# A change to a kernel

A Trainium2 kernel in raw Bass. Each change is traced through the code before it is run; then its result is given, and at the end why.

## The inputs

From the reference program:

~~~python
D_MODEL = 1024
BATCH = 1
SEQ = 1024
DEPTH = 1
DEC_BATCH = 1
DEC_SEQ = 64
PAST_LEN = 128
CHUNK = 64
D_CONV = D_MODEL
CONV_W = 31
D_GMLP = D_MODEL
GMLP_CHUNK = 128
GMLP_GROUPS = 8
GMLP_GW = D_GMLP // GMLP_GROUPS
N_HEADS = 8
HEAD_DIM = 128
N_KV = 2
GQA_G = N_HEADS // N_KV
IDX_HEADS = 8
IDX_DIM = 64
TOPK_MAX = 256
Q_BLOCK = 128
D_FF = 4 * D_MODEL
N_BRANCH = 3
EPS = 1e-6
IN_SPLIT = (2 * D_CONV, 2 * D_GMLP, N_HEADS * HEAD_DIM, N_KV * HEAD_DIM, N_KV * HEAD_DIM,
            IDX_HEADS * IDX_DIM, IDX_DIM, IDX_HEADS, N_BRANCH * D_MODEL)
IN_COLS = 2 * D_CONV + 2 * D_GMLP + N_HEADS * HEAD_DIM + 2 * N_KV * HEAD_DIM + IDX_HEADS * IDX_DIM + IDX_DIM + IDX_HEADS + N_BRANCH * D_MODEL
kernel_name = 'hybrid_stream_conv_gmlp_dsa_step'
_drawn_inputs = setup_inputs
def setup_inputs(seed: int = 0) -> dict:
    key = jax.random.key(seed)
    ks = iter(jax.random.split(key, 40))
    nrm = lambda shape, scale: scale * jax.random.normal(next(ks), shape, jnp.float32)
    D = D_MODEL
    return {
        'x_prompt': nrm((BATCH, SEQ, D), 1.0),
        'x_sample': nrm((DEC_BATCH, DEC_SEQ, D), 1.0),
        'c_prompt': nrm((BATCH, D), 1.0),
        'c_sample': nrm((DEC_BATCH, D), 1.0),
        'cache_k': nrm((DEPTH, DEC_BATCH, PAST_LEN, N_KV, HEAD_DIM), 1.0),
        'cache_v': nrm((DEPTH, DEC_BATCH, PAST_LEN, N_KV, HEAD_DIM), 1.0),
        'cache_kidx': nrm((DEPTH, DEC_BATCH, PAST_LEN, IDX_DIM), 1.0),
        'cache_conv': nrm((DEPTH, DEC_BATCH, CONV_W - 1, D_CONV), 0.5),
        'w_ada': nrm((DEPTH, D, 6 * D), 0.5 * D ** -0.5),
        'b_ada': nrm((DEPTH, 6 * D), 0.1),
        'g_norm1': 1.0 + nrm((DEPTH, D), 0.05),
        'w_in': nrm((DEPTH, D, IN_COLS), D ** -0.5),
        'w_dw': nrm((DEPTH, CONV_W, D_CONV), CONV_W ** -0.5),
        'b_dw': nrm((DEPTH, D_CONV), 0.02),
        'ln_c_g': 1.0 + nrm((DEPTH, D_CONV), 0.05),
        'ln_c_b': nrm((DEPTH, D_CONV), 0.02),
        'w_pa': nrm((DEPTH, D_CONV, D), D_CONV ** -0.5),
        'ln_v_g': 1.0 + nrm((DEPTH, D_GMLP), 0.05),
        'ln_v_b': nrm((DEPTH, D_GMLP), 0.02),
        'w_s': nrm((DEPTH, GMLP_GROUPS, GMLP_CHUNK, GMLP_CHUNK), GMLP_CHUNK ** -0.5),
        'b_s': 1.0 + nrm((DEPTH, GMLP_GROUPS, GMLP_CHUNK), 0.1),
        'w_pb': nrm((DEPTH, D_GMLP, D), D_GMLP ** -0.5),
        'g_q': 1.0 + nrm((DEPTH, HEAD_DIM), 0.05),
        'g_k': 1.0 + nrm((DEPTH, HEAD_DIM), 0.05),
        'w_pc': nrm((DEPTH, N_HEADS * HEAD_DIM, D), (N_HEADS * HEAD_DIM) ** -0.5),
        'w_o': nrm((DEPTH, D, D), D ** -0.5),
        'g_norm2': 1.0 + nrm((DEPTH, D), 0.05),
        'w_1': nrm((DEPTH, D, D_FF), D ** -0.5),
        'b_1': nrm((DEPTH, D_FF), 0.02),
        'w_2': nrm((DEPTH, D_FF, D), D_FF ** -0.5),
        'b_2': nrm((DEPTH, D), 0.02),
    }
def setup_inputs(seed=0):
    import zlib
    import numpy as np
    out = dict(_drawn_inputs(seed))
    spreads = {}
    factors = {'cache_k': 3.787,
     'cache_v': 2.789,
     'b_dw': 8.0,
     'ln_c_g': 8.0,
     'ln_c_b': 32.914,
     'ln_v_b': 2.909,
     'b_s': 4.396,
     'g_q': 8.0,
     'b_1': 6.128,
     'b_2': 47.329,
     'g_norm2': 3.456}
    for name, (base, spread) in spreads.items():
        noise = np.random.default_rng([zlib.crc32(name.encode()), seed]).standard_normal(out[name].shape)
        drawn = base * np.exp(spread * noise) if base else spread * noise
        out[name] = __import__('jax').numpy.asarray(drawn.astype(out[name].dtype))
    for name, factor in factors.items():
        out[name] = (out[name] * factor).astype(out[name].dtype)
    return out
~~~

## The kernel

This version passes the check below. Parts that the changes do not touch are left out, as marked.

~~~python
from contextlib import ExitStack
import concourse.bass as bass
from concourse import mybir
ALU = mybir.AluOpType
ACT = mybir.ActivationFunctionType
AX_X = mybir.AxisListType.X
F32 = mybir.dt.float32
F32R = mybir.dt.float32r
I32 = mybir.dt.int32
P = 128
D = 1024
KT = D // P
SEQ, DEC, PAST = 1024, 64, 128
TT = SEQ // P
CH = 3
CW = 364
NT = CH * CW
TOK = SEQ + DEC
CONV_W = 31
HIST = CONV_W - 1
APW = HIST + SEQ + HIST + DEC
CONV_N = APW - HIST
H, DH, NKV, G = 8, 128, 2, 4
IH, IDIM = 8, 64
CHUNK = 64
TOPK, TOPK_S = 256, 48
NKEY = SEQ + PAST + DEC
EPS = 1e-6
BIG = 1.0e30
LOW = -3.0e38
# ... lines 31 to 33 left out
C_VAL, C_GATE, C_U, C_V = 0, D, 2 * D, 3 * D
# ... lines 35 to 37 left out
C_QI = C_VV + NKV * DH
C_KI = C_QI + IH * IDIM
KIW = IDIM + IH
# ... lines 41 to 53 stand in the diff
N_MLP = N_WO + KT
GT = FG + KT
R_GN1, R_BDW, R_LCG, R_LCB, R_LVG, R_LVB, R_GN2, R_B2 = (KT * i for i in range(8))
R_B1 = 8 * KT
R_GQ = R_B1 + FF // P
R_GK = R_GQ + 1
# ... lines 60 to 65 stand in the diff
for _t in STILES:
    SOFF[_t] = sum(WIDTH[u] for u in STILES if u < _t)
SW = sum(WIDTH[t] for t in STILES)
NS = len(STILES)
BITS = 31
def kcol(t):
    return SEQ if t == TT else 0
def rows(t):
    return DEC if t == TT else P
def wait(eng, sem, value):
    if isinstance(value, int) and value <= 0:
        return
    eng.wait_ge(sem, value)
class Order:
    def __init__(self, eng, sem):
        self.eng, self.sem, self.n = eng, sem, 0
    def mark(self, ins):
        self.n += 1
        ins.then_inc(self.sem, 1)
    def settle(self):
        self.eng.wait_ge(self.sem, self.n)
def hybrid_stream_step(nc, x_prompt, x_sample, c_prompt, c_sample, cache_k, cache_v, cache_kidx, cache_conv,
# ... lines 88 to 91 left out
    with ExitStack() as ctx:
        def sem(name):
            return ctx.enter_context(nc.semaphore(name))
        base = 16640
        at = [base]
        def put(name, shape, dt=F32, offset=None):
            size = 4
            for s in shape[1:]:
                size *= s
            if offset is None:
                offset = at[0]
                at[0] += (size + 31) // 32 * 32
            return nc.alloc_sbuf_tensor_at(name, shape, dt, offset=offset)
        o_xa = at[0]
# ... lines 106 to 112 stand in the diff
        score = put("score", [P, SW])
        o_ap = at[0]
        apad = put("apad", [P, KT, APW])
        xT = put("xT", [P, KT, NT], offset=o_ap)
        qiT = put("qiT", [P, IH * IDIM // P, NT], offset=o_ap)
        kiT = put("kiT", [P, NKEY], offset=o_ap + 4 * (IH * IDIM // P) * NT)
        zT = put("zT", [P, KT, NT], offset=o_ap)
        probs1 = put("probs1", [P, G, SEQ], offset=o_ap)
        kT = put("kT", [P, NKV, NKEY])
        vtok = put("vtok", [P, TT + 2, NKV * DH])
        at[0] = max(at[0], o_b + 8 * KT * NT)
        raw = put("raw", [P, 2, KT, P])
        whi = put("whi", [P, 2, KT, P], F32R)
        wlo = put("wlo", [P, 2, KT, P], F32R)
        st = put("st", [P, 5, (TT + 1) * P])
# ... lines 128 to 133 stand in the diff
        o_q1 = at[0]
# ... lines 135 to 140 stand in the diff
        mod = put("mod", [P, 2, MODS])
        gain1 = put("gain1", [P, 2, KT])
        gain2 = put("gain2", [P, 2, KT])
        b2g = put("b2g", [P, 2, KT])
# ... lines 145 to 148 left out
        gq = put("gq", [P, 1])
        one = put("one", [P, 1])
        ones_row = put("ones_row", [1, P])
        bs_row = put("bs_row", [1, KT, P], offset=o_q1)
# ... lines 153 to 161 left out
        ri = put("ri", [P, H])
        assert at[0] <= nc.sbuf_usable_end, at[0]
        acc = ctx.enter_context(nc.psum_tensor("acc", [P, 2, CH, 512], F32))
# ... lines 165 to 170 stand in the diff
        m_d = nc.dram_tensor("m_d", [KT, P, NT], F32).ap()
        w_load = [sem("w_load0"), sem("w_load1")]
        w_hi, w_split = sem("w_hi"), sem("w_split")
        prod = sem("prod")
        ev_act = sem("ev_act")
        ev_dve = sem("ev_dve")
        o_dve, o_pool = sem("o_dve"), sem("o_pool")
        par_ld, par_tr, par_ok = sem("par_ld"), sem("par_tr"), sem("par_ok")
        ones_ok, iota_ok, dist_ok = sem("ones_ok"), sem("iota_ok"), sem("dist_ok")
# ... lines 180 to 186 stand in the diff
        kc_ld, kc_tr, kc_ev = sem("kc_ld"), sem("kc_tr"), sem("kc_ev")
        cv_ld = sem("cv_ld")
        ws_ld, ws_tr, ws_eva, ws_evd, ws_ok = (sem(n) for n in ("ws_ld", "ws_tr", "ws_eva", "ws_evd", "ws_ok"))
        bs_ld = sem("bs_ld")
        sc_mm, sc_relu, sc_add = sem("sc_mm"), sem("sc_relu"), sem("sc_add")
        mask_ok = sem("mask_ok")
        srch = sem("srch")
        glu_done = sem("glu_done")
        hist_ld, hist_tr, hist_ok = sem("hist_ld"), sem("hist_tr"), sem("hist_ok")
        conv_ch, conv_ok = sem("conv_ch"), sem("conv_ok")
        gate_st = [sem("gate_st0"), sem("gate_st1")]
        qk_mm, qk_rt, qk_ri, qk_ok = sem("qk_mm"), sem("qk_rt"), sem("qk_ri"), sem("qk_ok")
        kv_tr, kv_ev, k_out, q_st, out_dma = sem("kv_tr"), sem("kv_ev"), sem("k_out"), sem("q_st"), sem("out_dma")
# ... lines 200 to 204 left out
        vg_ch, vg_ok, vg_tr, vg_ev = sem("vg_ch"), sem("vg_ok"), sem("vg_tr"), sem("vg_ev")
# ... lines 206 to 217 left out
        win = w_in[0].rearrange("(k p) c -> p k c", p=P)
        v_pa, v_pb, v_pc, v_o, v_1 = (w[0].rearrange("(k p) c -> p k c", p=P) for w in (w_pa, w_pb, w_pc, w_o, w_1))
        v_2 = w_2[0].rearrange("(g k p) c -> g p k c", p=P, k=FG)
        v_ada = w_ada[0].rearrange("(k p) c -> p k c", p=P)
        x_rows = [x_prompt[0, t * P:(t + 1) * P, :] for t in range(TT)] + [x_sample[0]]
        def stage(i, n=NT, p=P):
            return st[0:p, i, 0:n]
        def chunks(ap):
            return ap.rearrange("p (c n) -> p c n", c=CH)
        def product(s, m=P):
            return acc[0:m, s, :, 0:CW]
# ... lines 229 to 232 left out
        def flat(ap, n):
            return ap.rearrange("p (c n) -> p c n", n=n)
# ... lines 235 to 241 left out
        SCORES = [(t, c, min(512, WIDTH[t] - c), h) for t in STILES for c in range(0, WIDTH[t], 512)
                  for h in range(IH)]
        NSC = len(SCORES)
# ... lines 245 to 261 left out
        def _(sp):
# ... lines 263 to 270 left out
            sp.dma_start(st[0:CONV_W, 3, 0:D], w_dw[0]).then_inc(par_ld, 16)
            def load_x(t):
                if t >= 3:
                    sp.wait_ge(x_tr, 2 * (t - 3) + 2)
# ... lines 275 to 288 stand in the diff
            load_w(N_KI, win[:, :, C_KI:C_KI + KIW], 0, KIW)
            load_w(N_QI, win[:, :, C_QI:C_QI + P], N_QI % 2)
            sp.wait_ge(x_eva, TT + 1)
            sp.wait_ge(x_evd, TT + 1)
            sp.wait_ge(ones_ok, 6)
            sp.dma_start(xT_d, xT[:, :, :]).then_inc(xs_d, 16)
# ... lines 295 to 312 stand in the diff
            load_run(N_WO, v_o, KT)
            with sp.Fori(0, NG) as g:
# ... lines 315 to 327 left out
        def _(pool):
            own = Order(pool, o_pool)
            own.mark(nc.gpsimd.memset(ident[:, :], 0.0))
            nc.gpsimd.memset(mean_d[:, :], 1.0 / D).then_inc(ones_ok, 1)
            nc.gpsimd.memset(mean_h[:, :], 1.0 / DH).then_inc(ones_ok, 1)
            nc.gpsimd.memset(ones_row[:, :], 1.0).then_inc(ones_ok, 1)
# ... lines 334 to 341 stand in the diff
            def split_tile(n, count, s, m=P, k=KT):
                pool.wait_ge(w_load[s], 16 * count)
                wait(pool, prod, n - 1)
                part = raw[:, s, 0:k, 0:m]
                nc.gpsimd.tensor_tensor(whi[:, s, 0:k, 0:m], part, one[:, 0:1].unsqueeze(2).broadcast_to([P, k, m]),
                                        ALU.mult).then_inc(w_hi, 1)
                pool.wait_ge(w_hi, n + 1)
                nc.gpsimd.tensor_tensor(wlo[:, s, 0:k, 0:m], part, whi[:, s, 0:k, 0:m].bitcast(F32),
                                        ALU.subtract).then_inc(w_split, 1)
            def split_pair(n0, i, j):
                split_tile(2 * i + (n0 + j), i + ((n0 + j) // 2 + 1), (n0 + j) % 2)
# ... lines 353 to 359 left out
            lo_parts(xa, 0)
            split_tile(2, 2, 0)
            pool.wait_ge(ws_eva, 1)
# ... lines 363 to 370 stand in the diff
                for j in range(2):
                    split_pair(N_GLU + 2, i, j)
                pool.wait_ge(ev_act, 2 * i + (N_GLU + 2))
                nc.gpsimd.tensor_tensor(apad[:, bass.ds(i, 1), HIST:HIST + SEQ], st[:, 2:3, 0:SEQ],
# ... lines 375 to 383 stand in the diff
                part = probs(a, h)
                nc.gpsimd.tensor_scalar(part, part, ri[0:part.shape[0], i % H:i % H + 1], None, ALU.mult).then_inc(pr_ok, 1)
            for b, (n0, x) in enumerate(((N_PC + 2, xb), (N_PB + 2, xa))):
# ... lines 387 to 418 left out
        @block.scalar
        def _(act):
# ... lines 421 to 428 stand in the diff
                nc.scalar.activation(xT[:, 0:4, P * t:P * t + r],
                                     aux[:, 0, 0:4 * r].rearrange("p (k n) -> p k n", k=4), ACT.Copy).then_inc(x_eva, 1)
# ... lines 431 to 444 left out
            act.dma_start(st[:, 3, 0:D].rearrange("p (g j) -> p g j", g=KT),
                          w_s[0].rearrange("g i j -> i g j")).then_inc(ws_ld, 16)
# ... lines 447 to 453 stand in the diff
            nc.scalar.activation(wmT[:, 4:8, :], flat(aux[:, 1, :], P), ACT.Copy).then_inc(ws_eva, 1)
            act.wait_ge(xs_d, 16)
            for j in range(IH * IDIM // P):
                act.wait_ge(prod, N_QI + j + 1)
                nc.scalar.activation(chunks(qiT[:, j, :]), product((N_QI + j) % 2), ACT.Copy).then_inc(ev_act, 1)
            act.wait_ge(kw_ev, 4)
# ... lines 460 to 493 stand in the diff
                nc.scalar.activation(chunks(stage(0)), product(s), ACT.Copy)
                nc.scalar.activation(chunks(stage(1)), product(s), ACT.Square).then_inc(ev_act, 1)
                for c in range(CH):
                    act.wait_ge(qk_mm, CH * idx + (c + 1))
# ... lines 498 to 505 left out
            for j in range(NKV):
                n = N_KV + NKV + j
                act.wait_ge(prod, n + 1)
                act.wait_ge(qk_ok, NKV)
# ... lines 510 to 517 stand in the diff
                for j in range(2):
                    qk_tile(2 * i + (N_Q + j), (N_Q + j) % 2, 2 * i + (NKV + j))
                    act.wait_ge(qk_ok, 2 * i + (NKV + j + 1))
# ... lines 521 to 526 stand in the diff
                    wait(act, ln_mm, first + max(k - 1, 0))
                    nc.scalar.activation(stage(k % 2), src[:, k, 0:NT], ACT.Square).then_inc(ln_sq, 1)
# ... lines 529 to 531 left out
                nc.scalar.activation(chunks(stage(2)), product(0), ACT.Copy).then_inc(ln_mean, 1)
                act.wait_ge(ln_var, nth + 1)
                nc.scalar.activation(stage(4), stage(3), ACT.Sqrt, bias=eps[:, 0:1]).then_inc(ln_rt, 1)
# ... lines 535 to 540 stand in the diff
                    nc.scalar.activation(stage(j), stage(j), ACT.Silu, bias=par[:, bass.ds(2 * i + (R_LCB + j), 1)],
                                         scale=par[:, bass.ds(2 * i + (R_LCG + j), 1)]).then_inc(lnc_s, 1)
                    act.wait_ge(lnc_s, 2 * i + (j + 1))
                    act.dma_start(ya_d[bass.ds(2 * i + j, 1)].rearrange("a p n -> p (a n)"), stage(j)).then_inc(ya_st[j], 16)
# ... lines 545 to 547 left out
            act.dma_start(new_conv_p[0, 0], st[0:HIST, 4, 0:D]).then_inc(tl_st, 16)
            act.dma_start(new_conv_s[0, 0], st[0:HIST, 3, 0:D]).then_inc(tl_st, 16)
            with act.Fori(0, KT // 2) as i:
                for j in range(2):
# ... lines 552 to 570 stand in the diff
                            act.wait_ge(yb_ok, 2 * i + (j + 1))
                        nc.scalar.activation(st[:, 4, a:b], aux[:, (m + 1) % 2, 0:b - a], ACT.Copy).then_inc(mix_ev, 1)
# ... lines 573 to 672 left out
        def _(dve):
# ... lines 674 to 685 left out
            own.mark(nc.vector.tensor_scalar(gq[:, :], par[:, R_GQ:R_GQ + 1], float(DH) ** -0.5, None, ALU.mult))
            for t in range(TT + 1):
                dve.wait_ge(x_tr, 2 * t + 2)
# ... lines 689 to 704 stand in the diff
                for k in range(KT):
                    wait(dve, h_ok, KT * nth + k if k else 0)
                    step(nc.vector.tensor_tensor(stage(0), src[:, k, :], stage(3), ALU.mult))
                    wait(dve, h_lo, KT * nth + k - 1 if k > 1 else 0)
                    out = 1 + 3 * (k % 2)
                    for g, (a, b) in enumerate(((0, SEQ), (SEQ, NT))):
                        ins = nc.vector.tensor_scalar(st[:, out, a:b], st[:, 0, a:b], gain[:, g, k:k + 1],
# ... lines 712 to 731 left out
            nc.vector.tensor_copy(wmT[:, 0:4, :], flat(aux[:, 0, :], P)).then_inc(ws_evd, 1)
            dve.wait_ge(kc_tr, 1)
            nc.vector.tensor_copy(kT[:, :, SEQ:SEQ + PAST], flat(aux[:, 0, 0:2 * P], P)).then_inc(kc_ev, 1)
            dve.wait_ge(kw_ev, 4)
# ... lines 736 to 741 stand in the diff
                out = score_of(t)[:, c:c + w]
                part = st[0:rows(t), i % 2, 0:w]
                if h == 0:
                    nc.vector.tensor_scalar(out, part, wi[0:rows(t), t, h:h + 1], None, ALU.mult).then_inc(sc_add, 1)
# ... lines 746 to 758 left out
            PER_BIT = NS + 4
# ... lines 760 to 783 left out
            with dve.Fori(0, KT) as i:
# ... lines 785 to 799 left out
                for w in range(2, CONV_W):
                    link(nc.vector.scalar_tensor_tensor(conv, row[:, w:w + CONV_N], tap[:, w:w + 1], conv,
                                                        ALU.mult, ALU.add))
                link(nc.vector.scalar_tensor_tensor(conv, row[:, 0:CONV_N], tap[:, 0:1], conv, ALU.mult, ALU.add))
                nc.vector.tensor_scalar(row[:, 0:SEQ], conv[:, 0:SEQ], 1.0, None, ALU.mult)
# ... lines 805 to 839 stand in the diff
                step(nc.vector.scalar_tensor_tensor(chunks(stage(3)), product(1), 1.0, chunks(stage(3)),
                                                    ALU.mult, ALU.subtract))
# ... lines 842 to 888 left out
            def mix_pair(i):
                for j in range(2):
# ... lines 891 to 896 left out
                    nc.vector.tensor_scalar(stage(0), stage(0), par[:, bass.ds(2 * i + (R_LVG + j), 1)],
                                            par[:, bass.ds(2 * i + (R_LVB + j), 1)], ALU.mult, ALU.add).then_inc(vg_ok, 1)
                    wait(dve, gv_st, 16 * (2 * i + j))
                    wait(dve, mix_mm, 6 * i + 3 * j)
                    for m, (a, w, r) in enumerate(((0, 512, P), (512, 512, P), (SEQ, P, P))):
# ... lines 902 to 907 stand in the diff
                mix_pair(i)
            dve.wait_ge(gv_st, 16 * KT)
# ... lines 910 to 1001 left out
        def _(pe):
# ... lines 1003 to 1012 left out
            for t in range(TT + 1):
                r = rows(t)
                pe.wait_ge(x_ld[t % 3], 16 * (t // 3 + 1))
                for half, done in ((0, x_eva), (1, x_evd)):
                    wait(pe, done, t)
                    for k in range(4):
                        last = nc.tensor.transpose(aux[:, half, r * k:r * (k + 1)],
# ... lines 1020 to 1022 left out
            def square_sums(first):
                for k in range(KT):
                    pe.wait_ge(sq_ok, first + k + 1)
                    for c in range(CH):
                        last = nc.tensor.matmul(acc[:, 1, c, 0:CW], mean_d[:, :], st[:, k % 2, CW * c:CW * (c + 1)],
                                                start=(k == 0), stop=(k == KT - 1))
# ... lines 1029 to 1043 stand in the diff
                    for k in range(nk):
                        for p, (w, half) in enumerate(((whi, 0), (whi, 1), (wlo, 0))):
                            last = nc.tensor.matmul(acc[0:m, s, c, 0:CW], w[:, s, k, 0:m],
# ... lines 1047 to 1052 stand in the diff
                        wait(pe, evacuated, 2 * i + (base + j - 1))
                        gemm(2 * i + (n0 + j), (n0 + j) % 2, x)
                if base == 0:
                    pair(0)
                with pe.Fori(int(base == 0), count // 2) as i:
                    pair(i)
# ... lines 1059 to 1074 left out
            for half in range(2):
                for g in range(4):
                    last = nc.tensor.transpose(aux[:, half, P * g:P * (g + 1)],
# ... lines 1078 to 1080 left out
            for n in range(NKV):
                last = nc.tensor.transpose(aux[:, 0, P * n:P * (n + 1)], st[:, 4, P * (n + 1):P * (n + 2)], ident[:, :])
            last.then_inc(kc_tr, 1)
# ... lines 1084 to 1106 stand in the diff
                    if c < 2:
                        wait(pe, qk_rt, CH * idx)
                    else:
                        pe.wait_ge(qk_rt, CH * idx + 1)
# ... lines 1111 to 1114 left out
            def to_tokens(src, first, done):
                for m, (tiles, bank) in enumerate(((range(0, 4), 0), (range(4, 8), 1), ((TT,), 0))):
                    if m == 2:
                        pe.wait_ge(done, first + 1)
                    for q, t in enumerate(tiles):
# ... lines 1120 to 1126 stand in the diff
                if j:
                    pe.wait_ge(kv_ev, CH * j)
# ... lines 1129 to 1141 left out
            pe.wait_ge(kv_ev, CH * 2 * NKV)
            with pe.Fori(0, H // 2) as i:
                for j in range(2):
# ... lines 1145 to 1150 stand in the diff
                        nc.tensor.matmul(acc[:, 0, c, 0:CW], mean_d[:, :], src[:, k, CW * c:CW * (c + 1)],
                                         start=(k == 0), stop=(k == KT - 1))
                    pe.wait_ge(ln_sq, KT * nth + k + 1)
                    for c in range(CH):
                        last = nc.tensor.matmul(acc[:, 1, c, 0:CW], mean_d[:, :], st[:, k % 2, CW * c:CW * (c + 1)],
                                                start=(k == 0), stop=(k == KT - 1))
                    last.then_inc(ln_mm, 1)
# ... lines 1158 to 1164 stand in the diff
                for k in range(4):
                    last = nc.tensor.transpose(aux[0:HIST, m % 2, P * k:P * (k + 1)], ctail[:, 4 * (m % 2) + k, m // 2, :],
                                               ident[:, :])
                last.then_inc(tail_tr, 1)
# ... lines 1169 to 1175 stand in the diff
            pe.wait_ge(bs_ld, 16)
# ... lines 1177 to 1184 stand in the diff
                        last.then_inc(vg_tr, 1)
                    g = bass.ds(2 * i + j, 1)
# ... lines 1187 to 1295 left out
~~~

## The check

Each version is built for the chip and then run in the instruction-level simulator with its race detector on. The run must end, and the outputs must be finite and agree with the reference within bounds. A version can fail by a data race, a semaphore race, a deadlock, NaN or inf, wrong values, a read of memory that it has not written, or a refusal by the build. The simulator fills memory that was never written with NaN and refuses most reads of bytes that still belong to an earlier tile.

## Change 1, to the kernel above

~~~diff
--- before.py
+++ after.py
@@ -41,13 +41,13 @@
 C_GL = C_KI + KIW
 N_KI = 0
 N_QI = 1
-N_GLU = N_QI + IH * IDIM // P
+N_KV = N_QI + IH * IDIM // P
+N_Q = N_KV + 2 * NKV
+N_GLU = N_Q + H
 N_GATE = N_GLU + 2 * KT
-N_KV = N_GATE + 3 * KT
-N_Q = N_KV + 2 * NKV
-N_VG = N_Q + H
-N_U = N_VG + KT
-N_PC = N_U + KT
+N_U = N_GATE + 3 * KT
+N_VG = N_U + KT
+N_PC = N_VG + KT
 N_PB = N_PC + KT
 N_PA = N_PB + KT
 N_WO = N_PA + KT
@@ -60,6 +60,8 @@
 R_N = R_GK + 1
 M_SH1, M_SC1, M_G1, M_SH2, M_SC2, M_G2 = (KT * i for i in range(6))
 MODS = 6 * KT
+MOD1 = 2 * KT
+ADA1 = MOD1 // 2
 STILES = list(range(2, TT)) + [TT]
 WIDTH = [(t + 1) * P for t in range(TT)] + [PAST + DEC]
 SOFF = {}
@@ -106,7 +108,7 @@
         xa = put("xa", [P, 2, KT, NT], F32R)
         x1T = put("x1T", [P, KT, NT], offset=o_xa)
         xf = put("xf", [P, 2, FG, NT], F32R, offset=o_xa + 4 * KT * NT)
-        wada = put("wada", [P, 4, KT, 2 * P], offset=o_xa)
+        wada = put("wada", [P, ADA1, KT, 2 * P], offset=o_xa)
         o_b = at[0]
         xb = put("xb", [P, 2, KT, NT], F32R)
         at[0] = o_b
@@ -128,6 +130,7 @@
         ident = put("ident", [P, P])
         mean_d = put("mean_d", [P, P])
         mean_h = put("mean_h", [P, P])
+        o_dist = at[0]
         dist = put("dist", [P, SEQ])
         dist01 = put("dist01", [P, 3 * P])
         wmT = put("wmT", [P, KT, P])
@@ -135,6 +138,7 @@
         qt = put("qt", [P, H, P])
         qt2 = put("qt2", [P, H, P], offset=o_q1 - 4 * KT * P)
         kiwi = put("kiwi", [P, TT + 1, KIW], offset=o_q1)
+        wmod = [put(f"wmod{j}", [P, KT, P], offset=o) for j, o in enumerate((o_dist, o_q1))]
         par = put("par", [P, R_N])
         mod_b = put("mod_b", [P, MODS + 2 * KT])
         cT = put("cT", [P, 2, KT])
@@ -165,6 +169,7 @@
         aux = ctx.enter_context(nc.psum_tensor("aux", [P, 2, 512], F32))
         xT_d = nc.dram_tensor("xT_d", [P, KT, NT], F32).ap()
         gate_d = nc.dram_tensor("gate_d", [3 * KT, P, NT], F32).ap()
+        u_d = nc.dram_tensor("u_d", [KT, P, NT], F32).ap()
         q_d = nc.dram_tensor("q_d", [H, P, NT], F32).ap()
         ya_d = nc.dram_tensor("ya_d", [KT, P, NT], F32).ap()
         yb_d = nc.dram_tensor("yb_d", [KT, P, NT], F32).ap()
@@ -180,7 +185,9 @@
         x_ld = [sem(f"x_ld{i}") for i in range(3)]
         x_tr, x_eva, x_evd, xs_d = sem("x_tr"), sem("x_eva"), sem("x_evd"), sem("xs_d")
         silu_ok, ada_mm, mod_ok = sem("silu_ok"), sem("ada_mm"), sem("mod_ok")
-        ada_ld = [sem(f"ada_ld{i}") for i in range(4)]
+        ada_ld = sem("ada_ld")
+        wmod_ld = [sem("wmod_ld0"), sem("wmod_ld1")]
+        u_ld = sem("u_ld")
         sq_ok, sq_mm, rt_ok = sem("sq_ok"), sem("sq_mm"), sem("rt_ok")
         h_ok, h_hi, h_lo = sem("h_ok"), sem("h_hi"), sem("h_lo")
         kw_tr, kw_ev, ki_ok = sem("kw_tr"), sem("kw_ev"), sem("ki_ok")
@@ -275,14 +282,10 @@
                 sp.dma_start(stage(t % 3, D, rows(t)), x_rows[t]).then_inc(x_ld[t % 3], 16)
             for t in range(3):
                 load_x(t)
-            for s in range(4):
-                sp.dma_start(wada[:, s], v_ada[:, :, 2 * P * s:2 * P * (s + 1)]).then_inc(ada_ld[s], 16)
-            for t in range(3, TT + 1):
-                load_x(t)
-            with sp.Fori(1, MODS // 8) as i:
-                for s in range(4):
-                    sp.wait_ge(ada_mm, 4 * i + (s - 3))
-                    sp.dma_start(wada[:, s], v_ada[:, :, bass.ds((4 * i + s) * 2 * P, 2 * P)]).then_inc(ada_ld[s], 16)
+            for s in range(ADA1):
+                sp.dma_start(wada[:, s], v_ada[:, :, 2 * P * s:2 * P * (s + 1)]).then_inc(ada_ld, 16)
+                if s < TT - 2:
+                    load_x(s + 3)
             def load_w(n, src, s, m=P, k=KT):
                 wait(sp, w_split, n - 1)
                 sp.dma_start(raw[:, s, 0:k, 0:m], src).then_inc(w_load[s], 16)
@@ -295,18 +298,34 @@
             sp.dma_start(vtok[:, TT, :], cache_v[0, 0].rearrange("j n d -> j (n d)")).then_inc(cv_ld, 16)
             for j in range(1, 4):
                 load_w(N_QI + j, win[:, :, C_QI + P * j:C_QI + P * (j + 1)], (N_QI + j) % 2)
-            with sp.Fori(0, KT) as i:
-                for j, col in enumerate((C_VAL, C_GATE)):
-                    load_w(N_GLU + 2 * i + j, win[:, :, bass.ds(P * i + col, P)], (N_GLU + j) % 2)
             def load_run(n0, view, count, col=0):
                 with sp.Fori(0, count // 2) as i:
                     for j in range(2):
                         load_w(n0 + 2 * i + j, view[:, :, bass.ds(2 * P * i + (col + P * j), P)], (n0 + j) % 2)
-            load_run(N_GATE, win, 3 * KT, C_GL)
+            def load_wmod(i, j):
+                if not isinstance(i, int) or i:
+                    sp.wait_ge(ada_mm, 2 * i + (ADA1 + j - 1))
+                sp.dma_start(wmod[j][:, :, :], v_ada[:, :, bass.ds(2 * P * i + (MOD1 + j) * P, P)]).then_inc(wmod_ld[j], 16)
+            def gate_pair(i):
+                for j in range(2):
+                    load_w(N_GATE + 2 * i + j, win[:, :, bass.ds(2 * P * i + (C_GL + P * j), P)], (N_GATE + j) % 2)
+                for j in range(2):
+                    load_wmod(i, j)
             load_run(N_KV, win, 2 * NKV, C_K)
             load_run(N_Q, win, H, C_Q)
+            with sp.Fori(0, KT) as i:
+                for j, col in enumerate((C_VAL, C_GATE)):
+                    load_w(N_GLU + 2 * i + j, win[:, :, bass.ds(P * i + col, P)], (N_GLU + j) % 2)
+            sp.wait_ge(out_dma, 32)
+            gate_pair(0)
+            with sp.Fori(1, 3 * KT // 2) as i:
+                gate_pair(i)
+            with sp.Fori(0, KT // 2) as i:
+                for j in range(2):
+                    load_w(N_U + 2 * i + j, win[:, :, bass.ds(2 * P * i + (C_U + P * j), P)], (N_U + j) % 2)
+                for j in range(2):
+                    load_wmod(i + 3 * KT // 2, j)
             load_run(N_VG, win, KT, C_V)
-            load_run(N_U, win, KT, C_U)
             load_run(N_PC, v_pc, KT)
             load_run(N_PB, v_pb, KT)
             load_run(N_PA, v_pa, KT)
@@ -334,8 +353,6 @@
             nc.gpsimd.memset(eps[:, :], EPS).then_inc(ones_ok, 1)
             nc.gpsimd.memset(one[:, :], 1.0)
             nc.gpsimd.memset(xT[:, :, TOK:NT], 0.0).then_inc(ones_ok, 1)
-            nc.gpsimd.iota(dist[:, :], pattern=[[-1, SEQ]], base=SEQ - P, channel_multiplier=1,
-                           allow_small_or_imprecise_dtypes=True).then_inc(iota_ok, 1)
             own.settle()
             nc.gpsimd.affine_select(out=ident[:, :], in_=ident[:, :], compare_op=ALU.not_equal, fill=1.0,
                                     base=0, pattern=[[-1, P]], channel_multiplier=1).then_inc(ones_ok, 1)
@@ -363,8 +380,9 @@
             pool.wait_ge(ws_evd, 1)
             nc.gpsimd.affine_select(out=wmT[:, :, :], in_=wmT[:, :, :], compare_op=ALU.is_ge, fill=0.0,
                                     base=0, pattern=[[0, KT], [1, P]], channel_multiplier=-1).then_inc(ws_ok, 1)
-            for n in range(3, N_GLU + 2):
-                split_tile(n, n // 2 + 1, n % 2)
+            with pool.Fori(0, (N_GLU - 1) // 2) as i:
+                for j in range(2):
+                    split_pair(3, i, j)
             pool.wait_ge(sc_mm, NSC)
             nc.gpsimd.memset(apad[:, :, 0:HIST], 0.0).then_inc(glu_done, 1)
             with pool.Fori(0, KT) as i:
@@ -375,9 +393,15 @@
                                         st[:, 3:4, 0:SEQ], ALU.mult)
                 nc.gpsimd.tensor_tensor(apad[:, bass.ds(i, 1), APW - DEC:APW], st[:, 2:3, SEQ:TOK],
                                         st[:, 3:4, SEQ:TOK], ALU.mult).then_inc(glu_done, 1)
-            with pool.Fori(0, (N_PC - N_GATE) // 2) as i:
+            with pool.Fori(0, (N_VG - N_GATE) // 2) as i:
                 for j in range(2):
                     split_pair(N_GATE + 2, i, j)
+            pool.wait_ge(ada_mm, ADA1 + MODS - MOD1)
+            nc.gpsimd.iota(dist[:, :], pattern=[[-1, SEQ]], base=SEQ - P, channel_multiplier=1,
+                           allow_small_or_imprecise_dtypes=True).then_inc(iota_ok, 1)
+            with pool.Fori(0, KT // 2) as i:
+                for j in range(2):
+                    split_pair(N_VG + 2, i, j)
             for i in range(len(ATT) * G):
                 a, h = divmod(i, G)
                 pool.wait_ge(rs_ok, i + 1)
@@ -421,8 +445,6 @@
             act.wait_ge(par_ok, 3)
             nc.scalar.activation(cT[:, :, :], mod_b[:, MODS:MODS + 2 * KT].rearrange("p (g k) -> p g k", g=2),
                                  ACT.Silu).then_inc(silu_ok, 1)
-            act.wait_ge(iota_ok, 1)
-            nc.scalar.activation(dist[:, :], dist[:, :], ACT.Abs).then_inc(dist_ok, 1)
             for t in range(TT + 1):
                 act.wait_ge(x_tr, 2 * t + 1)
                 r = rows(t)
@@ -447,7 +469,6 @@
             act.dma_start(st[:, 4, 0:IDIM], cache_kidx[0, 0]).then_inc(kc_ld, 16)
             act.dma_start(st[:, 4, IDIM:2 * IDIM], cache_kidx[0, 0]).then_inc(kc_ld, 16)
             act.dma_start(st[:, 4, P:3 * P], cache_k[0, 0].rearrange("j n d -> j (n d)")).then_inc(kc_ld, 16)
-            act.dma_start(st[0:HIST, 2, 0:D], cache_conv[0, 0]).then_inc(hist_ld, 16)
             act.wait_ge(prod, N_KI + 1)
             nc.scalar.activation(chunks(stage(0, NT, KIW)), product(0, KIW), ACT.Copy).then_inc(ev_act, 1)
             act.wait_ge(ws_tr, 2)
@@ -460,34 +481,6 @@
             act.dma_start(new_ki_p[0, 0].rearrange("(t p) c -> p t c", p=P), kiwi[:, 0:TT, 0:IDIM]).then_inc(out_dma, 16)
             act.dma_start(new_ki_s[0, 0], kiwi[0:DEC, TT, 0:IDIM]).then_inc(out_dma, 16)
             act.wait_ge(kw_tr, 3)
-            act.wait_ge(ki_ok, 1)
-            for i, (t, c, w, h) in enumerate(SCORES):
-                act.wait_ge(sc_mm, i + 1)
-                wait(act, sc_add, i - 1)
-                nc.scalar.activation(st[0:rows(t), i % 2, 0:w], aux[0:rows(t), i % 2, 0:w], ACT.Relu).then_inc(sc_relu, 1)
-            act.wait_ge(hist_tr, 1)
-            act.wait_ge(ws_tr, 2)
-            with act.Fori(0, KT) as i:
-                act.wait_ge(prod, 2 * i + (N_GLU + 1))
-                act.wait_ge(glu_done, i + 1)
-                nc.scalar.activation(chunks(stage(2)), product(N_GLU % 2), ACT.Copy).then_inc(ev_act, 1)
-                act.wait_ge(prod, 2 * i + (N_GLU + 2))
-                nc.scalar.activation(chunks(stage(3)), product((N_GLU + 1) % 2), ACT.Sigmoid).then_inc(ev_act, 1)
-            act.wait_ge(sc_add, NSC)
-            def gate_pair(i):
-                for j in range(2):
-                    act.wait_ge(prod, 2 * i + (N_GATE + 1 + j))
-                    wait(act, gate_st[j], 16 * i)
-                    nc.scalar.activation(chunks(stage(j)), product((N_GATE + j) % 2), ACT.Sigmoid).then_inc(ev_act, 1)
-                    act.wait_ge(ev_act, 2 * i + (N_GATE + 1 + j))
-                    act.dma_start(gate_d[bass.ds(2 * i + j, 1)].rearrange("a p n -> p (a n)"),
-                                  stage(j)).then_inc(gate_st[j], 16)
-            gate_pair(0)
-            with act.Fori(1, 3 * KT // 2) as i:
-                gate_pair(i)
-            for j in range(2):
-                act.wait_ge(gate_st[j], 16 * 3 * KT // 2)
-            act.wait_ge(glu_done, KT + 1)
             def qk_tile(n, s, idx):
                 act.wait_ge(prod, n + 1)
                 wait(act, qk_ok, idx)
@@ -510,8 +503,6 @@
                 wait(act, kv_tr, CH * (NKV + j) if j else 0)
                 nc.scalar.activation(chunks(stage(0)), product(n % 2), ACT.Copy).then_inc(ev_act, 1)
             act.wait_ge(kv_ev, CH * 2 * NKV)
-            act.wait_ge(out_dma, 32)
-            act.dma_start(bs_row[:, :, :], b_s[0:1]).then_inc(bs_ld, 16)
             act.dma_start(new_v_p[0, 0].rearrange("(t p) n d -> p t (n d)", p=P), vtok[:, 0:TT, :]).then_inc(out_dma, 16)
             act.dma_start(new_v_s[0, 0].rearrange("j n d -> j (n d)"), vtok[0:DEC, TT + 1, :]).then_inc(out_dma, 16)
             def query_pair(i):
@@ -521,6 +512,43 @@
                     act.dma_start(q_d[bass.ds(2 * i + j, 1)].rearrange("a p n -> p (a n)"), stage(4)).then_inc(q_st, 16)
             with act.Fori(0, H // 2) as i:
                 query_pair(i)
+            act.wait_ge(qk_ok, NKV + H)
+            act.dma_start(st[0:HIST, 2, 0:D], cache_conv[0, 0]).then_inc(hist_ld, 16)
+            for i, (t, c, w, h) in enumerate(SCORES):
+                act.wait_ge(sc_mm, i + 1)
+                wait(act, sc_add, i - 1)
+                nc.scalar.activation(st[0:rows(t), i % 2, 0:w], aux[0:rows(t), i % 2, 0:w], ACT.Relu).then_inc(sc_relu, 1)
+            act.wait_ge(hist_tr, 1)
+            act.wait_ge(ws_tr, 2)
+            with act.Fori(0, KT) as i:
+                act.wait_ge(prod, 2 * i + (N_GLU + 1))
+                act.wait_ge(glu_done, i + 1)
+                nc.scalar.activation(chunks(stage(2)), product(N_GLU % 2), ACT.Copy).then_inc(ev_act, 1)
+                act.wait_ge(prod, 2 * i + (N_GLU + 2))
+                nc.scalar.activation(chunks(stage(3)), product((N_GLU + 1) % 2), ACT.Sigmoid).then_inc(ev_act, 1)
+            act.wait_ge(sc_add, NSC)
+            def gate_pair(i):
+                for j in range(2):
+                    act.wait_ge(prod, 2 * i + (N_GATE + 1 + j))
+                    wait(act, gate_st[j], 16 * i)
+                    nc.scalar.activation(chunks(stage(j)), product((N_GATE + j) % 2), ACT.Sigmoid).then_inc(ev_act, 1)
+                    act.wait_ge(ev_act, 2 * i + (N_GATE + 1 + j))
+                    act.dma_start(gate_d[bass.ds(2 * i + j, 1)].rearrange("a p n -> p (a n)"),
+                                  stage(j)).then_inc(gate_st[j], 16)
+            gate_pair(0)
+            with act.Fori(1, 3 * KT // 2) as i:
+                gate_pair(i)
+            with act.Fori(0, KT // 2) as i:
+                for j in range(2):
+                    act.wait_ge(prod, 2 * i + (N_U + 1 + j))
+                    act.wait_ge(gate_st[j], 16 * i + 16 * 3 * KT // 2)
+                    nc.scalar.activation(chunks(stage(j)), product((N_U + j) % 2), ACT.Gelu_apprx_tanh).then_inc(ev_act, 1)
+                    act.wait_ge(ev_act, 2 * i + (N_U + 1 + j))
+                    act.dma_start(u_d[bass.ds(2 * i + j, 1)].rearrange("a p n -> p (a n)"), stage(j)).then_inc(gate_st[j], 16)
+            for j in range(2):
+                act.wait_ge(gate_st[j], 16 * 4 * KT // 2)
+            act.wait_ge(ada_mm, ADA1 + MODS - MOD1)
+            act.dma_start(bs_row[:, :, :], b_s[0:1]).then_inc(bs_ld, 16)
             def layer_norm_stats(src, nth):
                 first = KT * nth
                 for k in range(KT):
@@ -535,6 +563,8 @@
             act.wait_ge(conv_ok, KT)
             act.wait_ge(qk_ok, NKV + H)
             layer_norm_stats(apad, 0)
+            act.wait_ge(iota_ok, 1)
+            nc.scalar.activation(dist[:, :], dist[:, :], ACT.Abs).then_inc(dist_ok, 1)
             def swish_pair(i):
                 for j in range(2):
                     act.wait_ge(lnc_n, 2 * i + (j + 1))
@@ -552,19 +582,18 @@
                     act.wait_ge(prod, 2 * i + (N_VG + j + 1))
                     nc.scalar.activation(zT[:, bass.ds(2 * i + j, 1), :].rearrange("p a (c n) -> p (a c) n", c=CH),
                                          product((N_VG + j) % 2), ACT.Gelu_apprx_tanh).then_inc(ev_act, 1)
-            act.wait_ge(ev_act, N_U)
+            act.wait_ge(ev_act, N_PC)
             act.wait_ge(ya_st[0], 16 * KT // 2)
             act.wait_ge(ya_st[1], 16 * KT // 2)
             layer_norm_stats(zT, 1)
             with act.Fori(0, KT // 2) as i:
                 for j in range(2):
+                    act.wait_ge(vg_ok, 2 * i + (j + 1))
+                    act.dma_start(zT[:, bass.ds(2 * i + j, 1), :].rearrange("p a n -> p (a n)"),
+                                  u_d[bass.ds(2 * i + j, 1)].rearrange("a p n -> p (a n)")).then_inc(u_ld, 16)
                     act.wait_ge(vg_ev, 6 * i + (3 * j + 3))
                     act.dma_start(new_gv_s[0, 0, :, bass.ds(2 * P * i + P * j, P)],
                                   st[0:DEC, 1, SEQ:SEQ + P]).then_inc(gv_st, 16)
-                    act.wait_ge(prod, 2 * i + (N_U + j + 1))
-                    act.wait_ge(vg_ok, 2 * i + (j + 1))
-                    nc.scalar.activation(zT[:, bass.ds(2 * i + j, 1), :].rearrange("p a (c n) -> p (a c) n", c=CH),
-                                         product((N_U + j) % 2), ACT.Gelu_apprx_tanh).then_inc(ev_act, 1)
                     for m, (a, b) in enumerate(((0, 512), (512, SEQ), (SEQ, TOK))):
                         act.wait_ge(mix_mm, 6 * i + (3 * j + m + 1))
                         if m == 0:
@@ -689,16 +718,15 @@
                 r = rows(t)
                 nc.vector.tensor_copy(xT[:, 4:8, P * t:P * t + r],
                                       aux[:, 1, 0:4 * r].rearrange("p (k n) -> p k n", k=4)).then_inc(x_evd, 1)
-            dve.wait_ge(ada_mm, MODS // 2)
-            for g in range(2):
-                nc.vector.tensor_tensor(mod[:, g, :], flat(acc[:, 0, 0, 0:2 * MODS], 2)[:, :, g], mod_b[:, 0:MODS],
-                                        ALU.add).then_inc(mod_ok, 1)
-            dve.wait_ge(mod_ok, 2)
-            for g in range(2):
-                for gain, m, r in ((gain1, M_SC1, R_GN1), (gain2, M_SC2, R_GN2)):
+            def modulation(psum, a, b, done, gain, m, r):
+                for g in range(2):
+                    nc.vector.tensor_tensor(mod[:, g, a:b], flat(psum, 2)[:, :, g], mod_b[:, a:b], ALU.add).then_inc(mod_ok, 1)
+                dve.wait_ge(mod_ok, done)
+                for g in range(2):
                     own.mark(nc.vector.scalar_tensor_tensor(gain[:, g, :], mod[:, g, m:m + KT], 1.0, par[:, r:r + KT],
                                                             ALU.add, ALU.mult))
-                own.mark(nc.vector.tensor_tensor(b2g[:, g, :], mod[:, g, M_G2:M_G2 + KT], par[:, R_B2:R_B2 + KT], ALU.mult))
+            dve.wait_ge(ada_mm, ADA1)
+            modulation(acc[:, 0, 0, 0:2 * MOD1], 0, MOD1, 2, gain1, M_SC1, R_GN1)
             def normalise(src, nth, gain, shift, add_b2):
                 dve.wait_ge(rt_ok, nth + 1)
                 step(nc.vector.reciprocal(stage(3), stage(2)))
@@ -736,6 +764,36 @@
             scale = float(IDIM) ** -0.5 * float(IH) ** -0.5
             nc.vector.tensor_scalar(wi[:, 0:TT, :], kiwi[:, 0:TT, IDIM:KIW], scale, None, ALU.mult)
             nc.vector.tensor_scalar(wi[0:DEC, TT, :], kiwi[0:DEC, TT, IDIM:KIW], scale, None, ALU.mult).then_inc(ki_ok, 1)
+            dve.wait_ge(ws_tr, 2)
+            def norm_qk(idx, out_pieces, gain):
+                dve.wait_ge(qk_rt, CH * idx + CH)
+                nc.vector.reciprocal(stage(3), stage(2)).then_inc(qk_ri, 1)
+                dve.wait_ge(qk_ri, idx + 1)
+                for out, a, b in out_pieces:
+                    ins = nc.vector.scalar_tensor_tensor(out, st[:, 0, a:b], gain, st[:, 3, a:b], ALU.mult, ALU.mult)
+                ins.then_inc(qk_ok, 1)
+            for j in range(NKV):
+                norm_qk(j, [(kT[:, j, 0:SEQ], 0, SEQ), (kT[:, j, SEQ + PAST:NKEY], SEQ, TOK)], par[:, R_GK:R_GK + 1])
+                if j:
+                    dve.wait_ge(k_out, 16 * 2 * j)
+                for m, (a, w, r) in enumerate(((0, 512, P), (512, 512, P), (SEQ, P, DEC))):
+                    dve.wait_ge(kv_tr, CH * j + m + 1)
+                    nc.vector.tensor_copy(st[0:r, 4, a:a + w], aux[0:r, m % 2, 0:w]).then_inc(kv_ev, 1)
+            dve.wait_ge(cv_ld, 16)
+            for j in range(NKV):
+                for m, (a, b, r) in enumerate(((0, 4, P), (4, 8, P), (TT + 1, TT + 2, DEC))):
+                    dve.wait_ge(kv_tr, CH * (NKV + j) + m + 1)
+                    nc.vector.tensor_copy(vtok[0:r, a:b, DH * j:DH * (j + 1)],
+                                          flat(aux[0:r, m % 2, 0:P * (b - a)], P)).then_inc(kv_ev, 1)
+            dve.wait_ge(k_out, 16 * 2 * NKV)
+            def query_pair(i):
+                for j in range(2):
+                    wait(dve, q_st, 16 * (2 * i + j))
+                    norm_qk(2 * i + (NKV + j), [(stage(4), 0, NT)], gq[:, 0:1])
+            query_pair(0)
+            with dve.Fori(1, H // 2) as i:
+                query_pair(i)
+            dve.wait_ge(q_st, 16 * H)
             dve.wait_ge(ki_ok, 1)
             for i, (t, c, w, h) in enumerate(SCORES):
                 dve.wait_ge(sc_relu, i + 1)
@@ -805,35 +863,10 @@
                 nc.vector.tensor_scalar(row[:, TOK:NT], conv[:, 0:NT - TOK], 0.0, None, ALU.mult)
                 nc.vector.tensor_copy(row[:, SEQ:TOK], conv[:, CONV_N - DEC:CONV_N]).then_inc(conv_ok, 1)
                 dve.wait_ge(conv_ok, i + 1)
-            def norm_qk(idx, out_pieces, gain):
-                dve.wait_ge(qk_rt, CH * idx + CH)
-                nc.vector.reciprocal(stage(3), stage(2)).then_inc(qk_ri, 1)
-                dve.wait_ge(qk_ri, idx + 1)
-                for out, a, b in out_pieces:
-                    ins = nc.vector.scalar_tensor_tensor(out, st[:, 0, a:b], gain, st[:, 3, a:b], ALU.mult, ALU.mult)
-                ins.then_inc(qk_ok, 1)
-            for j in range(NKV):
-                norm_qk(j, [(kT[:, j, 0:SEQ], 0, SEQ), (kT[:, j, SEQ + PAST:NKEY], SEQ, TOK)], par[:, R_GK:R_GK + 1])
-                if j:
-                    dve.wait_ge(k_out, 16 * 2 * j)
-                for m, (a, w, r) in enumerate(((0, 512, P), (512, 512, P), (SEQ, P, DEC))):
-                    dve.wait_ge(kv_tr, CH * j + m + 1)
-                    nc.vector.tensor_copy(st[0:r, 4, a:a + w], aux[0:r, m % 2, 0:w]).then_inc(kv_ev, 1)
-            dve.wait_ge(cv_ld, 16)
-            for j in range(NKV):
-                for m, (a, b, r) in enumerate(((0, 4, P), (4, 8, P), (TT + 1, TT + 2, DEC))):
-                    dve.wait_ge(kv_tr, CH * (NKV + j) + m + 1)
-                    nc.vector.tensor_copy(vtok[0:r, a:b, DH * j:DH * (j + 1)],
-                                          flat(aux[0:r, m % 2, 0:P * (b - a)], P)).then_inc(kv_ev, 1)
-            dve.wait_ge(k_out, 16 * 2 * NKV)
-            def query_pair(i):
-                for j in range(2):
-                    wait(dve, q_st, 16 * (2 * i + j))
-                    norm_qk(2 * i + (NKV + j), [(stage(4), 0, NT)], gq[:, 0:1])
-            query_pair(0)
-            with dve.Fori(1, H // 2) as i:
-                query_pair(i)
-            dve.wait_ge(q_st, 16 * H)
+            dve.wait_ge(ada_mm, ADA1 + MODS - MOD1)
+            modulation(aux[:, 0, 0:2 * (MODS - MOD1)], MOD1, MODS, 4, gain2, M_SC2, R_GN2)
+            for g in range(2):
+                own.mark(nc.vector.tensor_tensor(b2g[:, g, :], mod[:, g, M_G2:M_G2 + KT], par[:, R_B2:R_B2 + KT], ALU.mult))
             def layer_norm_stats(nth):
                 dve.wait_ge(ln_mean, nth + 1)
                 step(nc.vector.tensor_tensor(stage(3), stage(2), stage(2), ALU.mult))
@@ -902,6 +935,7 @@
                         dve.wait_ge(vg_tr, 6 * i + (3 * j + m + 1))
                         nc.vector.tensor_copy(st[0:r, 1, a:a + w], aux[0:r, m % 2, 0:w]).then_inc(vg_ev, 1)
                     dve.wait_ge(mix_ev, 6 * i + (3 * j + 3))
+                    dve.wait_ge(u_ld, 16 * (2 * i + (j + 1)))
                     nc.vector.tensor_tensor(row, row, stage(4), ALU.mult).then_inc(yb_ok, 1)
             mix_pair(0)
             with dve.Fori(1, KT // 2) as i:
@@ -1029,15 +1063,14 @@
                     last.then_inc(sq_mm, 1)
             square_sums(0)
             pe.wait_ge(silu_ok, 1)
-            with pe.Fori(0, MODS // 8) as i:
-                for s in range(4):
-                    pe.wait_ge(ada_ld[s], 16 * i + 16)
-                    for m in range(2):
-                        for k in range(KT):
-                            last = nc.tensor.matmul(acc[:, 0, 0, bass.ds(16 * i + (4 * s + 2 * m), 2)],
-                                                    wada[:, s, k, P * m:P * (m + 1)], cT[:, :, k],
-                                                    start=(k == 0), stop=(k == KT - 1))
-                    last.then_inc(ada_mm, 1)
+            for s in range(ADA1):
+                pe.wait_ge(ada_ld, 16 * (s + 1))
+                for m in range(2):
+                    for k in range(KT):
+                        last = nc.tensor.matmul(acc[:, 0, 0, 4 * s + 2 * m:4 * s + 2 * m + 2],
+                                                wada[:, s, k, P * m:P * (m + 1)], cT[:, :, k],
+                                                start=(k == 0), stop=(k == KT - 1))
+                last.then_inc(ada_mm, 1)
             def gemm(n, s, x, m=P, nk=KT):
                 pe.wait_ge(w_split, n + 1)
                 for c in range(CH):
@@ -1047,6 +1080,12 @@
                                                     x[:, half, k, CW * c:CW * (c + 1)],
                                                     start=(k == 0 and p == 0), stop=(k == nk - 1 and p == 2))
                 last.then_inc(prod, 1)
+            def modulate(i, j):
+                pe.wait_ge(wmod_ld[j], 16 * i + 16)
+                for k in range(KT):
+                    last = nc.tensor.matmul(aux[:, 0, bass.ds(4 * i + 2 * j, 2)], wmod[j][:, k, :], cT[:, :, k],
+                                            start=(k == 0), stop=(k == KT - 1))
+                last.then_inc(ada_mm, 1)
             def gemm_pairs(n0, count, x, evacuated, base):
                 def pair(i):
                     for j in range(2):
@@ -1084,23 +1123,6 @@
             for j in range(1, IH * IDIM // P):
                 pe.wait_ge(ev_act, N_QI + j - 1)
                 gemm(N_QI + j, (N_QI + j) % 2, xa)
-            pe.wait_ge(ev_act, N_GLU)
-            pe.wait_ge(ki_ok, 1)
-            pe.wait_ge(kc_ev, 1)
-            pe.wait_ge(ws_eva, 1)
-            for i, (t, c, w, h) in enumerate(SCORES):
-                wait(pe, sc_relu, i - 1)
-                half = IDIM * (h % 2)
-                nc.tensor.matmul(aux[0:rows(t), i % 2, 0:w], qiT[half:half + IDIM, h // 2, P * t:P * t + rows(t)],
-                                 kiT[half:half + IDIM, kcol(t) + c:kcol(t) + c + w], start=True, stop=True).then_inc(sc_mm, 1)
-            pe.wait_ge(sc_relu, NSC)
-            pe.wait_ge(hist_ld, 16)
-            for k in range(KT):
-                last = nc.tensor.transpose(aux[:, 0, 32 * k:32 * k + HIST], st[0:HIST, 2, P * k:P * (k + 1)],
-                                           ident[0:HIST, 0:HIST])
-            last.then_inc(hist_tr, 1)
-            gemm_pairs(N_GLU, 2 * KT, xa, ev_act, N_GLU)
-            gemm_pairs(N_GATE, 3 * KT, xa, ev_act, N_GATE)
             def head_means(idx):
                 pe.wait_ge(ev_act, idx + (N_KV + 1) if idx_is_k(idx) else idx + (N_KV + 1 + NKV))
                 for c in range(CH):
@@ -1120,7 +1142,8 @@
                         part = src(t)
                         last = nc.tensor.transpose(aux[0:part.shape[1], bank, P * q:P * (q + 1)], part, ident[:, :])
                     yield last
-            pe.wait_ge(hist_ok, 1)
+            pe.wait_ge(kc_ev, 1)
+            pe.wait_ge(ws_eva, 1)
             for j in range(NKV):
                 pe.wait_ge(ev_act, N_KV + j - 1)
                 gemm(N_KV + j, (N_KV + j) % 2, xa)
@@ -1145,6 +1168,27 @@
                     pe.wait_ge(ev_act, 2 * i + (N_Q + j - 1))
                     gemm(2 * i + (N_Q + j), (N_Q + j) % 2, xa)
                     head_means(2 * i + (NKV + j))
+            pe.wait_ge(ev_act, N_GLU)
+            pe.wait_ge(ki_ok, 1)
+            pe.wait_ge(qk_rt, CH * (NKV + H))
+            for i, (t, c, w, h) in enumerate(SCORES):
+                wait(pe, sc_relu, i - 1)
+                half = IDIM * (h % 2)
+                nc.tensor.matmul(aux[0:rows(t), i % 2, 0:w], qiT[half:half + IDIM, h // 2, P * t:P * t + rows(t)],
+                                 kiT[half:half + IDIM, kcol(t) + c:kcol(t) + c + w], start=True, stop=True).then_inc(sc_mm, 1)
+            pe.wait_ge(sc_relu, NSC)
+            pe.wait_ge(hist_ld, 16)
+            for k in range(KT):
+                last = nc.tensor.transpose(aux[:, 0, 32 * k:32 * k + HIST], st[0:HIST, 2, P * k:P * (k + 1)],
+                                           ident[0:HIST, 0:HIST])
+            last.then_inc(hist_tr, 1)
+            gemm_pairs(N_GLU, 2 * KT, xa, ev_act, N_GLU)
+            pe.wait_ge(hist_ok, 1)
+            with pe.Fori(0, (N_VG - N_GATE) // 2) as i:
+                for j in range(2):
+                    pe.wait_ge(ev_act, 2 * i + (N_GATE + j - 1))
+                    gemm(2 * i + (N_GATE + j), (N_GATE + j) % 2, xa)
+                    modulate(i, j)
             def layer_norm_sums(src, nth):
                 for k in range(KT):
                     for c in range(CH):
@@ -1158,7 +1202,7 @@
             pe.wait_ge(conv_ok, KT)
             pe.wait_ge(ev_act, N_VG)
             layer_norm_sums(apad, 0)
-            pe.wait_ge(qk_rt, CH * (NKV + H))
+            pe.wait_ge(mod_ok, 4)
             for m in range(4):
                 if m >= 2:
                     pe.wait_ge(tail_ev, m - 1)
@@ -1169,7 +1213,7 @@
             pe.wait_ge(ln_ok, 1)
             pe.wait_ge(lnc_n, KT)
             gemm_pairs(N_VG, KT, xa, ev_act, N_VG)
-            pe.wait_ge(ev_act, N_U)
+            pe.wait_ge(ev_act, N_PC)
             layer_norm_sums(zT, 1)
             pe.wait_ge(ln_ok, 2)
             pe.wait_ge(tail_ev, 4)
@@ -1177,8 +1221,6 @@
             pe.wait_ge(ws_ok, 1)
             def mix_pair(i):
                 for j in range(2):
-                    pe.wait_ge(ev_act, 2 * i + (N_U + j - 1))
-                    gemm(2 * i + (N_U + j), (N_U + j) % 2, xa)
                     pe.wait_ge(vg_ok, 2 * i + (j + 1))
                     wait(pe, mix_ev, 6 * i + 3 * j)
                     for last in to_tokens(lambda t: st[:, 0, P * t:P * (t + 1)], 6 * i + 3 * j, vg_ev):
~~~

### Trace

1. The hunks in order.
- Tile numbers become N_KV=5, N_Q=9, N_GLU=17, N_GATE=33, N_U=57, N_VG=65, N_PC=73.
- MOD1=16 and ADA1=8 are added.
- `wada` grows to 8 slots; `wmod[0]` overlays `dist` and `wmod[1]` overlays `kiwi`/`qt`/`bs_row`. `u_d` is new.
- Semaphores: `ada_ld` goes from four to one; `wmod_ld` (two) and `u_ld` are new.
- SP: eight `wada` loads interleaved with x, then K/V and Q before GLU, `wmod` loads beside gate and U, and a new `out_dma` wait.
- Pool: a rolled split loop; `iota` moves after the modulation.
- Act: scores, GLU, gate and U follow the queries; `bs_row` and Abs move; U goes through `u_d`.
- DVE: `modulation` is split in two; the q/k work moves ahead of the scores; a `u_ld` wait is added.
- PE: unrolled ada, then `modulate` into `aux` bank 0, with sections reordered.

2. Space. `wada` takes 8·8·256·4 = 65536 bytes per partition; `xa`, whose place it shares, takes 2·8·1092·4 = 69888. It fits. `wmod` takes 8·128·4 = 4096, equal to `dist` (1024·4) and to `qt` (8·128·4). Nothing extends the layout.

3. Do the split counts line up? `Fori(0, (N_GLU-1)//2)` makes 8 trips. With `split_pair(3,i,j)`, n runs 3, 4, ..., 18, with load counts 2, 3, ..., matching the old `range(3, N_GLU + 2)` at the new N_GLU. GLU splits 19..34, the gate/U loop (16 trips) 35..66, and the VG loop 67..74, so PC starts at 75 = N_PC+2. Slots alternate by parity. The numbering closes.

4. The first ada loads. SP issues, with no wait between them except the x-slot waits:
`sp.dma_start(wada[:, s], ...).then_inc(ada_ld, 16)` for s=0..7.
PE then runs `pe.wait_ge(ada_ld, 16 * (s + 1))` and reads `wada[:, s]`. Does value 16 mean slot 0? At s=0, `load_x(3)` follows, which waits for x tile 0 to be transposed; that says nothing of `wada[0]`. Slot 1's DMA is issued while slot 0's may be in flight, and so on. The removed code had `ada_ld[s]`, one semaphore per slot. The Trainium skill's DMA page states that completion is not FIFO per issuing engine, and that two DMAs in flight on one semaphore let a later one's engine completions fill the earlier one's count. So 16 can be met by parts of slots 0 and 1. At s=3, the value 64 can be met with slot 3 partly landed and slot 4 contributing. Only s=7, value 128, requires all eight.

5. Does something earlier on PE order the loads? `square_sums(0)` needs all nine x tiles. The x loads have their own semaphores, and `silu_ok` concerns `cT`. None waits on `ada_ld`. SP also has no wait on `ada_ld`. The seven waits below 128 are therefore ambiguous: different increments can meet them, and the matmul can read bytes of `wada[s]` still being written. This is a semaphore race, with a possible data race behind it.

6. The `out_dma` wait. Act issues the two `new_ki` stores from `kiwi`, 16 each. The old code had `act.wait_ge(out_dma, 32)` before the two `new_v` stores on the same semaphore; that line is removed. Act now issues the `new_v` stores after only `kv_ev`. SP's `sp.wait_ge(out_dma, 32)` guards `wmod[1]`, which overwrites `kiwi`. Four stores can total 64, so 32 can be met by one `new_ki` and one `new_v` store. No printed line makes Act wait for the `new_ki` stores first. This is a second semaphore race, later in the run.

7. The `wmod` cycle. For i≥1, `load_wmod` waits `ada_mm >= 2i+7+j`; the slot's last reader `modulate(i-1,j)` raises it to 8+2(i-1)+j+1 = 2i+7+j. Exact. `wmod_ld[j]` has one load in flight at a time, because the next is issued only after its reader has finished. At i=15 the last column is 15·256+17·128+128 = 6144 = 6·D. `ada_mm` ends at 40, the value awaited by Pool, DVE and Act before `dist`, `aux` and `bs_row` are reused.

8. `aux` bank 0 in `modulate`. Columns reach 4·15+2+2 = 64. The two-column groups open and close one after another on PE, so clearing written bits for the bank breaks no open sum. `hist_ok` precedes the first write; `mod_ok` 4 precedes the tail transposes. DVE reads only after `ada_mm` 40, so no bank conflict is seen there.

9. A cycle of waits? PE needs Pool's split and Act's evacuation for each gate tile. SP loads the two raw tiles before the two `wmod` tiles, and its `ada_mm` waits look one trip back. Pool's `ada_mm` 40 wait comes after splits to n=66, while PE's last tile before it is 64. Act waits `iota_ok` after the first layer norm, whose inputs need nothing from Pool beyond that. No cycle appears.

10. The U detour. `gate_st[j]` reaches 16·12 after gates and 16·16 after U; Act waits for 256 before reading `u_d`, so the stores have landed. The load into `zT` follows `vg_ok`, after DVE has read that row, and DVE waits `u_ld` before its product. Successive `u_ld` loads are separated by DVE's order: the next `vg_ok` comes after the previous `u_ld` wait, so the count is unambiguous.

11. Moved q/k work. `kc_ev` and `ws_eva` precede the use of `aux`; DVE waits `ws_tr` 2 before it writes stage 3; Act waits `qk_ok` NKV+H before scores overwrite stages 0 and 1, and before the history load into stage 2. PE waits `qk_rt` 30 before scores in `aux`. These hold on the printed lines.

12. Weighing. Deadlock, space and indices close. What remains are two waits that different DMA completions can meet: `ada_ld` first, on all but the last of its eight values, then `out_dma` at 32. Both are visible in structure on any schedule, and `ada_ld` is met first. Values could still come out right when loads land in order, but a race detector should be expected to refuse the shared count. The forecast is a semaphore race on `ada_ld`.

Verdict before the run: it fails with a semaphore race (chance of passing: 12 in 100).

### Result

The version failed with a semaphore race.

~~~text
SemaphoreRace: PE (I-5635) waits for semaphore $125 ada_ld >= 112, which can be met by SP (I-142) (incremented it to 112) and also by SP (I-143) (incremented it to 128): on hardware the wait may pass after either.
~~~

## Trying a fix

Step 4 found it: PE's wait for `ada_ld` 112 at s=6 can be met by I-142 or by I-143, the eighth load. Only the total 128 names its increments, so each wait takes `16 * ADA1`. Step 6's `out_dma` slip is cured by Act's earlier wait for 32.

~~~diff
--- before.py
+++ after.py
@@ -504,4 +504,5 @@
                 nc.scalar.activation(chunks(stage(0)), product(n % 2), ACT.Copy).then_inc(ev_act, 1)
             act.wait_ge(kv_ev, CH * 2 * NKV)
+            act.wait_ge(out_dma, 32)
             act.dma_start(new_v_p[0, 0].rearrange("(t p) n d -> p t (n d)", p=P), vtok[:, 0:TT, :]).then_inc(out_dma, 16)
             act.dma_start(new_v_s[0, 0].rearrange("j n d -> j (n d)"), vtok[0:DEC, TT + 1, :]).then_inc(out_dma, 16)
@@ -1065,5 +1066,5 @@
             pe.wait_ge(silu_ok, 1)
             for s in range(ADA1):
-                pe.wait_ge(ada_ld, 16 * (s + 1))
+                pe.wait_ge(ada_ld, 16 * ADA1)
                 for m in range(2):
                     for k in range(KT):
~~~

All eight `wada` loads must land before the first modulation matmul, and no other increment of `ada_ld` remains. SP's loads need only x transposes that PE has already made, so no cycle arises. The `new_v` increments are then ordered after the two `new_ki` ones, so SP's 32 is unambiguous. No space or semaphore is added. The risk is a hidden fault in the moved sections, such as the later `gain2` and `b2g` writes, whose readers are left out. Chance of passing: 82 in 100.

The patched version passed the check.

The pass confirms that the shared count was the refused fault; nothing was run on a chip. The patch cures it but orders more than needed: only slot 6's wait was open, yet slots 0 to 5 now also wait for slot 7, which gives up their overlap with the later loads. "Only the total 128 names its increments" is false: 16 to 96 were ordered. "Step 6's `out_dma` slip" is no fault, and that hunk was not tested alone.

## Why change 1 failed

The deciding rule rests on the Trainium skill's DMA page: with two DMAs in flight on one semaphore, a later one's engine completions can fill the earlier one's count, so a wait below their total can pass early; the page advises one semaphore per in-flight slot. The four `ada_ld` semaphores, one per slot, kept to it before the change. Without them a wait below the total is sound only where the loads it counts have landed already, or where the later increments are ordered after the wait or after the counted increments. At 112 none of these holds for the loads of slots 6 and 7. A chip would be harmed too: engines finishing slot 7 early can fill the count while a share of slot 6 is missing, so the matmul can read stale weights (not run).

The trace in hindsight. The forecast was right; steps 4 and 5 decided it.

Step 5, "The seven waits below 128 are therefore ambiguous", is false, as is step 12's "all but the last": only 112 is. `load_x(8)` is issued after slot 5's load, and PE waits for `x_ld[2]` at 48 before the ada loop. A semaphore increment lands after every earlier write of its DMA engine, and these shapes likely use 16 engines, so slots 0 to 5 have landed before the waits at 16 to 96. Step 4's examples at 16 and 64 fail with them.

Step 6, "32 can be met by one `new_ki` and one `new_v` store", is false, and so is step 12's count of "two waits": DVE's `q_st` wait precedes the scores, and the later GLU splits and, through `w_split`, SP's wait follow them, so both `new_ki` stores, issued before the queries on Act, have landed. The patched version's added wait for 32 on Act was not needed for this.

The recounted sizes and tile numbers hold.

To carry over. When per-slot DMA semaphores are merged into one counted semaphore, check for each wait below the total whether a later load on it can be in flight, and whether a wait on another load issued in between orders the earlier ones.
